# A change to a kernel

A Trainium2 kernel in Tile. Each change is traced through the code before it is run; then its result is given, and at the end why.

## The inputs

From the reference program:

~~~python
D_MODEL = 1024
BATCH = 1
SEQ = 256
DEPTH = 2
N_GROUPS = 8
GROUP_DIM = D_MODEL // 16
MIX_W = N_GROUPS * GROUP_DIM
CONF_WIDTH = 31
LRU_CONV_WIDTH = 4
LRU_C = 8.0
SHORT_CONV_WIDTH = 3
MOBA_BLOCK = 256
MOBA_TOPK = 3
MOBA_QCHUNK = 32
ROPE_THETA = 10000.0
FFN_DIM = 2816
N_EXPERTS = 8
TOP_K = 2
EXPERT_DIM = 3584
EXPERT_ROWS = 256
EPS = 1e-6
N_EVEN = (DEPTH + 1) // 2
N_ODD = DEPTH // 2
kernel_name = "hybrid_conformer_rglru_shortconv_moba_moe"
F32 = jnp.float32
~~~

The reference program's inputs, by name, type and shape:

~~~text
x: float32 [1, 256, 1024]
c: float32 [1, 1024]
e_ada_w: float32 [1, 1024, 6144]
e_ada_b: float32 [1, 6144]
e_norm_mix: float32 [1, 1024]
e_norm_ffn: float32 [1, 1024]
e_w_in: float32 [1, 1024, 2048]
e_conv_a_w: float32 [1, 31, 512]
e_conv_a_b: float32 [1, 512]
e_ln_a_g: float32 [1, 512]
e_ln_a_b: float32 [1, 512]
e_conv_b_w: float32 [1, 4, 512]
e_conv_b_b: float32 [1, 512]
e_lru_wa: float32 [1, 8, 64, 64]
e_lru_ba: float32 [1, 512]
e_lru_wx: float32 [1, 8, 64, 64]
e_lru_bx: float32 [1, 512]
e_lru_lambda: float32 [1, 512]
e_w_out: float32 [1, 1024, 1024]
e_ffn_wg: float32 [1, 1024, 2816]
e_ffn_wu: float32 [1, 1024, 2816]
e_ffn_wd: float32 [1, 2816, 1024]
o_ada_w: float32 [1, 1024, 6144]
o_ada_b: float32 [1, 6144]
o_norm_mix: float32 [1, 1024]
o_norm_ffn: float32 [1, 1024]
o_w_in: float32 [1, 1024, 3072]
o_conv_c_w: float32 [1, 3, 512]
o_q_norm: float32 [1, 64]
o_k_norm: float32 [1, 64]
o_w_out: float32 [1, 1024, 1024]
o_router_w: float32 [1, 1024, 8]
o_router_b: float32 [1, 8]
o_moe_wg: float32 [1, 8, 1024, 3584]
o_moe_wu: float32 [1, 8, 1024, 3584]
o_moe_wd: float32 [1, 8, 3584, 1024]
~~~

## The kernel

This version passes the check below. Parts that the changes do not touch are left out, as marked.

~~~python
import math
from collections import deque
from contextlib import ExitStack
import numpy as np
import concourse.bass as bass
import concourse.tile as tile
from concourse import mybir
from concourse._compat import with_exitstack
F32 = mybir.dt.float32
F32R = mybir.dt.float32r
I32 = mybir.dt.int32
AF = mybir.ActivationFunctionType
OP = mybir.AluOpType
AX = mybir.AxisListType
P = 128
T = 256
D = 1024
KB = D // P
MIX = 512
MB = MIX // P
NE = 8
# ... lines 22 to 28 left out
UNIT = 2048
# ... lines 30 to 35 left out
MIXED = (0, 1, 2, 2, 2, 3, 3, 4, 10, 12, 12)
LATE = (0, 1, 2, 3)
OWO = (2, 0, 3, 1)
def stream_plan():
    plan = []
# ... lines 41 to 44 left out
    last = [_cols("e_w_in", lo) for lo in (512, 256, 768, 1024, 1280, 1536, 1792)]
    last += [_rows("e_w_out", lo) for lo in (512, 768, 0, 256)]
    done = 0
    for i, u in enumerate(last):
        plan.append(u)
        upto = MIXED[i]
        plan += ada[done:upto]
        done = upto
    ffn = []
    for c in range(FC):
        ffn += [_cols("e_ffn_wg", 256 * c), _cols("e_ffn_wu", 256 * c)]
        if c:
            ffn.append(_rows("e_ffn_wd", 256 * (c - 1)))
    ffn.append(_rows("e_ffn_wd", 256 * (FC - 1)))
    ada = _ada("e", 5) + _ada("o", 0, 1, 2, 4, 5)
    done = 0
    for i, u in enumerate(ffn):
        plan.append(u)
        upto = min(len(ada), (i + 1) * len(ada) // (len(ffn) - 2))
        plan += ada[done:upto]
        done = upto
# ... lines 66 to 70 left out
    for i, u in enumerate(odd):
        plan.append(u)
        n = LATE.count(i)
        plan += late[:n]
        del late[:n]
    return plan + [u for e in range(NE) for u in expert_units(e)]
PIECE = ((0, 512), (512, EJ - 512))
F_TILES = [(s, c) for s in range(2) for c in range(PIECE[s][1] // 32)]
def expert_units(e):
    units = [("gu", n, e, k, s) for s in range(2) for n in ("o_moe_wg", "o_moe_wu")
             for k in range(KB)]
    return units + [("wd", "o_moe_wd", e, i) for i in range(len(F_TILES) // 2)]
UPE = len(expert_units(0))
def unit_width(u):
    return 4 * PIECE[u[4]][1] if u[0] == "gu" else UNIT
def unit_data(u, w):
    kind = u[0]
    if kind == "ada":
        _, pre, n = u
        a = w[pre + "_ada_w"][0][:, 256 * n:256 * (n + 1)]
        return a.reshape(D, 2, P).transpose(2, 1, 0).reshape(P, UNIT)
    if kind == "cols":
        _, n, lo = u
        return w[n][0][:, lo:lo + 256].reshape(KB, P, 256).transpose(1, 0, 2).reshape(P, UNIT)
    if kind == "rows":
        _, n, lo = u
        return w[n][0][lo:lo + 256].reshape(2, P, D).transpose(1, 0, 2).reshape(P, UNIT)
    if kind == "half":
        _, n, e, k, lo = u
        a = w[n][0] if e is None else w[n][0, e]
        return (a[k * P:(k + 4) * P, lo:lo + 512].reshape(4, P, 512).transpose(1, 0, 2)
                .reshape(P, UNIT))
    if kind == "gu":
        _, n, e, k, s = u
# ... lines 105 to 109 left out
    _, n, e, i = u
    return np.concatenate([w[n][0, e].reshape(4, EJ, D)[:, r:r + 32].reshape(P, D)
                           for r in (PIECE[s][0] + 32 * c for s, c in F_TILES[2 * i:2 * i + 2])],
                          axis=1)
SMALL = [("c", 8), ("e_norm_mix", 8), ("e_norm_ffn", 8), ("o_norm_mix", 8), ("o_norm_ffn", 8),
# ... lines 115 to 118 left out
         ("ident", P)]
SMALL.sort(key=lambda s: not (s[0] == "c" or s[0].startswith("e_")))
# ... lines 121 to 126 left out
NSE = min(SM_AT[n][0] for n, _ in SMALL if n[:2] == "o_")
def small_data(w):
    out = np.zeros((P, NSM), np.float32)
    for n, width in SMALL:
        lo, hi = SM_AT[n]
        if n == "ident":
# ... lines 133 to 143 left out
        else:
            v = a.reshape(a.shape[0], -1, P).transpose(2, 1, 0).reshape(P, -1)
        out[:, lo:hi] = v
    return out
def gate_data(w):
    out = np.zeros((P, 2, MB, P), np.float32)
    for i, n in enumerate(("e_lru_wa", "e_lru_wx")):
        a = np.asarray(w[n])[0]
        for h in range(8):
            b, s = divmod(h, 2)
            out[s * DH:(s + 1) * DH, i, b, s * DH:(s + 1) * DH] = a[h]
    return out.reshape(P, -1)
CONST = [("perm", P), ("below", P), ("iota", P), ("hsel", 2), ("jless", NE * NE),
# ... lines 157 to 163 left out
LASTING = ("below", "iota", "hsel", "jless")
def const_data():
# ... lines 166 to 179 left out
    put("iota", np.broadcast_to(i + 1, (P, P)))
# ... lines 181 to 185 left out
    put("mask", np.concatenate([tri, np.zeros((P, P)), tri], axis=1))
# ... lines 187 to 192 left out
def place_of(plan):
    at, n, m = [], 0, 0
    for u in plan:
        if u[0] in ("gu", "wd"):
            at.append(("moe", m))
            m += 1
        else:
            at.append(("wst", n))
            n += 1
    return at, n
WHOLE = {("e_w_in", 256 * i) for i in range(8)} | {("e_w_out", 0), ("e_w_out", 256), ("o_w_out", 0)}
PART = 512
# ... lines 205 to 212 stand in the diff
    def __init__(self, parts=None, whole=None):
        self.parts, self.whole = parts, whole
    def __getitem__(self, s):
        if self.whole is not None:
            return self.whole[:, s], None
        h, l = self.parts[s.start // PART]
        s = slice(s.start % PART, (s.stop - 1) % PART + 1)
        return h[:, s], l[:, s]
class Stream:
    def __init__(self, nc, srcs, plan, raws, hl, ring, ahead):
        self.nc, self.srcs, self.plan = nc, srcs, plan
        self.at, self.dense = place_of(plan)
        self.hl, self.ring = hl, ring
        self.slots = deque([raws] * ring)
        self.issued = self.done = 0
        self.ahead = deque()
        self.ada = None
        self.bg = deque()
# ... lines 231 to 236 stand in the diff
        self.fill()
    def finish(self):
# ... lines 239 to 255 stand in the diff
        i = self.done
        u, t = self.plan[i], self.raw.pop(i)
        if u[1] == "o_w_out":
            self.spare = None
        if u[0] == "ada":
            self.ada(u, t)
        elif (u[1], u[2]) in WHOLE:
            self.ahead.append((u, Unit(whole=t)))
        else:
            self.ahead.append((u, self.split(t)))
# ... lines 266 to 268 left out
    def part(self, t, j):
# ... lines 270 to 274 left out
        h, l = [pool.tile([P, PART], F32R, name=a, bufs=n) for a in ("wh", "wl")]
        self.nc.scalar.copy(h, t[:, j:j + PART])
        self.nc.vector.tensor_tensor(l, t[:, j:j + PART], h.bitcast(F32), op=OP.subtract)
        return h, l
    def next(self, kind):
        assert self.plan[self.done][1] == kind, (self.plan[self.done], kind)
        return self.raw.pop(self.done)
    def prefetch(self, n=None):
        n = self.look if n is None else n
        while self.done < self.dense and len(self.ahead) < n:
            self.step()
    def take(self, kind=None):
        self.prefetch()
        u, w = self.ahead.popleft()
        assert kind is None or u[1] == kind, (u, kind)
# ... lines 290 to 295 left out
def trunk(ctx: ExitStack, tc: tile.TileContext, srcs, xt, small, gates, const, out):
    nc = tc.nc
    HIGH = 3000
    keep = ctx.enter_context(tc.tile_pool(name="keep", bufs=1))
    raws = ctx.enter_context(tc.tile_pool(name="raws", bufs=RING))
    hl = ctx.enter_context(tc.tile_pool(name="hl", bufs=1))
    tiny = ctx.enter_context(tc.tile_pool(name="tiny", bufs=4))
    psum = ctx.enter_context(tc.tile_pool(name="psum", bufs=4, space=bass.MemoryType.PSUM))
    S = Stream(nc, srcs, stream_plan(), raws, hl, RING, AHEAD)
    def mm_bank(name="mm"):
        return psum.tile([P, 512], F32, name="mm")
    def acc_bank():
        return psum.tile([P, 512], F32, name="acc")
    S.spare = spare = tc.alloc_tile_pool(name="spare", bufs=1, side="right")
    early = tc.alloc_tile_pool(name="early", bufs=1, side="right")
    sm_e = early.tile([P, NSE], F32, name="sm_e")
    nc.sync.dma_start(sm_e, small[:, :NSE])
    sm_o = keep.tile([P, NSM - NSE], F32, name="sm_o")
    nc.sync.dma_start(sm_o, small[:, NSE:])
    x = keep.tile([P, KB, T], F32, name="x")
    nc.sync.dma_start(x, xt)
    S.fill()
    cst = {n: (keep if n in LASTING else early).tile([P, w], F32, name=n) for n, w in CONST}
# ... lines 319 to 321 left out
    def con(name):
        return cst[name]
    ident = col("ident", 0, P)
    ones_d = keep.tile([P, 1], F32, name="ones_d")
    nc.gpsimd.memset(ones_d, 1.0 / D)
    ones_m = keep.tile([P, 1], F32, name="ones_m")
    nc.gpsimd.memset(ones_m, 1.0 / MIX)
    ones_1 = keep.tile([P, 1], F32, name="ones_1")
    nc.gpsimd.memset(ones_1, 1.0)
    neg_1 = keep.tile([P, 1], F32, name="neg_1")
    nc.gpsimd.memset(neg_1, -1.0)
    half_1 = keep.tile([P, 1], F32, name="half_1")
    nc.gpsimd.memset(half_1, 0.5)
    eps_1 = keep.tile([P, 1], F32, name="eps_1")
    nc.gpsimd.memset(eps_1, EPS)
    tiny_1 = keep.tile([P, 1], F32, name="tiny_1")
# ... lines 338 to 343 stand in the diff
    crow = early.tile([P, D], F32, name="crow")
    for g in range(2):
        ps = psum.tile([P, 512], F32, name="mm")
        for j in range(4):
            b = 4 * g + j
            nc.tensor.matmul(ps[:, j * P:(j + 1) * P], cact[:, b:b + 1].to_broadcast([P, P]), ident,
                             start=True, stop=True)
        nc.scalar.copy(crow[:, g * 512:(g + 1) * 512], ps)
    raw_mod = {p: keep.tile([P, 48], F32, name="raw_" + p) for p in "eo"}
    def ada(u, t):
        _, pre, n = u
        for b in range(2):
            src = t[:, b * D:(b + 1) * D]
            nc.vector.scalar_tensor_tensor(src, src, 1.0, crow, op0=OP.mult, op1=OP.mult,
                                           accum_out=raw_mod[pre][:, 2 * n + b:2 * n + b + 1])
        first = pre == "e" and n < 8
        if first or n % 4 == 3:
            s = slice(2 * n if first else 2 * n - 6, 2 * n + 2)
            nc.vector.tensor_tensor(mod[pre][:, s], raw_mod[pre][:, s],
                                    col(pre + "_ada_b", s.start, s.stop - s.start), op=OP.add)
    S.ada = ada
    def mod_col(pre, s, b, n=1):
        return mod[pre][:, s * KB + b:s * KB + b + n]
    def mm3(o, wh, wl, xh, xl, first, last, skip=False):
        nc.tensor.matmul(o, wh, xh, start=first, stop=False, skip_group_check=skip)
        nc.tensor.matmul(o, wh, xl, start=False, stop=False, skip_group_check=skip)
        nc.tensor.matmul(o, wl, xh, start=False, stop=last, skip_group_check=skip)
    def split(h, l, src):
        nc.scalar.copy(h, src)
        nc.vector.tensor_tensor(l, src, h.bitcast(F32), op=OP.subtract)
        return h, l
    def proj_in(xh, xl, name, early_k=0):
        w = S.take(name)
        ps = mm_bank()
# ... lines 378 to 381 left out
        for cb, k in order:
            o = ps[:, cb * T:(cb + 1) * T]
            wh, wl = w[k * 256 + cb * P:k * 256 + (cb + 1) * P]
            if wl is None:
                nc.tensor.matmul(o, wh, xh[:, k], start=(cb == 0 and k == 0), stop=(k == KB - 1),
                                 skip_group_check=True)
            else:
                mm3(o, wh, wl, xh[:, k], xl[:, k], cb == 0 and k == 0, k == KB - 1, skip=True)
        return ps
    def proj_out(banks, yh, yl, at, name, first, last, yf=None):
        w = S.take(name)
        order = [(k, d) for k in range(2) for d in range(KB)]
        if last:
            order = [(k, d) for b in range(4) for k in range(2) for d in (2 * b, 2 * b + 1)]
        for k, d in order:
            wh, wl = w[k * D + d * P:k * D + (d + 1) * P]
            o = banks[d // 2][:, (d % 2) * T:(d % 2 + 1) * T]
            st, sp = first and k == 0 and d % 2 == 0, bool(last) and k == 1
            if wl is None:
                nc.tensor.matmul(o, wh, yf[:, k], start=st, stop=sp, skip_group_check=True)
            else:
                mm3(o, wh, wl, yh[:, at + k], yl[:, at + k], st, sp, skip=True)
            if last and k == 1 and d % 2 == 1:
                last(d // 2)
    def rstd(v, n, scale=1.0, pool=None):
        a = (pool or tiny).tile([P, 4, n], F32, name="rs%d" % n)
        nc.scalar.activation(a[:, 1], v, AF.Sqrt, bias=eps_1, scale=scale)
        nc.scalar.activation(a[:, 0], v, AF.Identity, bias=eps_1, scale=scale)
# ... lines 410 to 418 left out
        nc.vector.scalar_tensor_tensor(a[:, 2], a[:, 3], 3.0, a[:, 2], op0=OP.subtract, op1=OP.mult)
        return a[:, 2]
    def keep_warm(n, w, m):
        ps = acc_bank()
        for _ in range(n):
            nc.tensor.matmul(ps[:, :P], w, m, start=True, stop=True)
    def bcast_tokens(ps, r):
        for t in range(2):
            nc.tensor.matmul(ps[:, t * P:(t + 1) * P], r[:, t:t + 1].to_broadcast([P, P]), ident,
                             start=True, stop=True)
    class Stats:
        def __init__(self, ones, n):
            self.ps, self.ones, self.n, self.i = None, ones, n, 0
        def add(self, sq):
            if self.ps is None:
                self.ps = mm_bank()
            for t in range(2):
                nc.tensor.matmul(self.ps[:, t:t + 1], sq[:, t * P:(t + 1) * P], self.ones,
                                 start=(self.i == 0 and t == 0), stop=(self.i == self.n - 1),
                                 skip_group_check=True)
            self.i += 1
        def row(self, warm=0):
# ... lines 441 to 443 left out
            if warm:
                keep_warm(warm, r[:, 0:1].to_broadcast([P, P]), ident)
            return ps[:, :T]
    def square_block(pool, src):
        sq = pool.tile([P, T], F32, name="xr", bufs=4)
        nc.scalar.activation(sq, src, AF.Square)
        return sq
    def modulate(pool, st, pre, gname, s_sh, s_sc, lead=None, whole=False, warm=0):
# ... lines 452 to 456 left out
        hs = {}
# ... lines 458 to 462 left out
        with tc.high_priority(offset=HIGH):
            r = st
            if isinstance(st, Stats):
                with tc.high_priority(offset=HIGH):
                    r = st.row(warm)
            for b in range(KB + 2):
# ... lines 469 to 471 left out
                if b < KB:
                    h = hs[b] = hh[:, b] if whole else pool.tile([P, T], F32, name="xr", bufs=4)
                    nc.vector.tensor_tensor(h, x[:, b], r, op=OP.mult)
                    nc.scalar.activation(h, h, AF.Identity, scale=am[:, b:b + 1],
# ... lines 476 to 478 left out
                if b == 2 and not S.ahead:
                    S.prefetch(1)
                if b >= 2 and not whole:
                    c = b - 2
                    nc.vector.tensor_tensor(hlo[:, c], hs.pop(c), hh[:, c].bitcast(F32),
                                            op=OP.subtract)
        return hh, hlo, r
    class Early:
        def __init__(self, pools, pre, gname, s_sh, s_sc):
# ... lines 488 to 493 left out
            self.sh = mod_col(pre, s_sh, 0, KB).unsqueeze(2).to_broadcast([P, KB, 2])
        def add(self, d):
            nc.scalar.activation(self.h[:, d, :T], x[:, d], AF.Copy, scale=self.am[:, d:d + 1])
# ... lines 497 to 507 left out
        def end(self, pool, r):
            bias = tiny.tile([P, 2], F32, name="eb")
            rs = pool.tile([P, T], F32, name="xr", bufs=4)
            o = pool.tile([P, 2, T], F32, name="first")
# ... lines 512 to 517 left out
    def residual(banks, pre, s_g, pool, also=None, early=None):
        st = None if also else Stats(ones_d, KB)
# ... lines 520 to 524 left out
        def bank(j):
            flush()
            with tc.high_priority(offset=2 * HIGH):
                ds = (2 * j, 2 * j + 1)
# ... lines 529 to 550 left out
    with tc.tile_pool(name="ev", bufs=1) as ev:
# ... lines 552 to 557 left out
        st = Stats(ones_d, 1)
        st.add(sq[:, 0])
        st = st.row()
# ... lines 561 to 563 left out
        hh, hlo, _ = modulate(ev, st, "e", "e_norm_mix", 0, 1, lead, True)
        nc.sync.dma_start(gw, gates)
        for n, _ in CONST:
            lo, hi = C_AT[n]
            nc.sync.dma_start(cst[n], const[:, lo:hi])
        S.look = 2
# ... lines 570 to 648 left out
        for g in range(2):
            pb = proj_in(hh, hlo, "e_w_in")
# ... lines 651 to 669 left out
        for g in range(2):
# ... lines 671 to 674 left out
            if g == 0:
                for b in range(MB):
# ... lines 677 to 680 left out
                    for i in range(2):
                        nc.scalar.activation(ri[:, i, b], ps[:, i * T:(i + 1) * T], AF.Tanh,
                                             scale=0.5, bias=hb[:, 1 + i, b:b + 1])
# ... lines 684 to 692 left out
        yh = ev.tile([P, MB, T], F32R, name="hh")
        yl = ev.tile([P, MB, T], F32R, name="hlo")
# ... lines 695 to 718 left out
        for g in range(2):
            if g == 1:
                res, st = residual(banks, "e", 2, ev)
            proj_out(banks, None, None, 0, "e_w_out", False, g == 1 and res, cv[:, 2 * g:2 * g + 2])
    with tc.tile_pool(name="ff", bufs=1) as ff:
        S.look = AHEAD
        hh, hlo, _ = modulate(ff, st, "e", "e_norm_ffn", 3, 4, warm=WARM[0])
# ... lines 726 to 729 left out
        for c in range(FC):
# ... lines 731 to 735 left out
            yh = ff.tile([P, 2, T], F32R, name="yh", bufs=2)
            yl = ff.tile([P, 2, T], F32R, name="yl", bufs=2)
# ... lines 738 to 743 left out
        xp = tc.alloc_tile_pool(name="xp", bufs=1, side="right")
        first = Early(((xp, "xsh"), (xp, "xsl")), "o", "o_norm_mix", 0, 1)
        res, st = residual(banks, "e", 5, ff, early=first)
# ... lines 747 to 750 left out
    with tc.tile_pool(name="oa", bufs=1) as oa:
# ... lines 752 to 783 left out
        ps = acc_bank()
# ... lines 785 to 801 left out
        def qk_turn(b2):
            ps = acc_bank()
            src = qk[:, 2 * b2:2 * b2 + 2]
# ... lines 805 to 807 left out
            cs = con("cos")[:, None, :].to_broadcast([P, 2, T])
# ... lines 809 to 834 left out
        def conv_b(g):
            pb = proj_in(hh, hlo, "o_w_in")
            s = slice(2 * g, 2 * g + 2)
            with tc.high_priority(offset=HIGH):
                nc.vector.tensor_tensor(yc[:, s], pb.rearrange("p (b t) -> p b t", b=2), yc[:, s],
                                        op=OP.mult)
        def score(h):
            b, s = divmod(h, 2)
            r = slice(s * DH, (s + 1) * DH)
# ... lines 844 to 846 left out
            for n, k in enumerate((slice(0, P), slice(P, 384))):
                nc.vector.scalar_tensor_tensor(sc_[:, h, k], ps[:, k], rqs[:, n, h:h + 1],
                                               con("mask")[:, k], op0=OP.mult, op1=OP.add)
            nc.vector.tensor_reduce(mx[:, h, 0:1], sc_[:, h, :P], axis=AX.X, op=OP.max)
            nc.vector.tensor_reduce(mx[:, h, 1:2], sc_[:, h, P:], axis=AX.X, op=OP.max)
            nc.vector.tensor_scalar(mx[:, h], mx[:, h], -1.0, None, op0=OP.mult)
            for n, k in enumerate((slice(0, P), slice(P, 384))):
# ... lines 854 to 856 left out
            for n, k in enumerate((slice(0, P), slice(P, 384))):
                if n:
                    nc.scalar.activation(sc_[:, h, k], sc_[:, h, k], AF.Copy,
                                         scale=sums[:, h, n:n + 1])
# ... lines 861 to 863 left out
        def weigh(b):
            po = acc_bank()
            for s in range(2):
                h = 2 * b + s
                pt = mm_bank()
                for j in range(3):
                    nc.tensor.transpose(pt[:, j * P:(j + 1) * P], sc_[:, h, j * P:(j + 1) * P],
                                        ident)
# ... lines 872 to 876 left out
                nc.tensor.matmul(o, v0, pts[:, :T], start=True, stop=False, skip_group_check=True)
                nc.tensor.matmul(o[:, P:], v1, pts[:, T:], start=False, stop=True,
                                 skip_group_check=True)
            h, l = yh[:, MB + b], yl[:, MB + b]
            return (nc.scalar.copy(h, po[:, :T]),
                    nc.vector.tensor_tensor(l, po[:, :T], h.bitcast(F32), op=OP.subtract))
# ... lines 883 to 899 left out
        yh = oa.tile([P, KB, T], F32R, name="hh")
        yl = oa.tile([P, KB, T], F32R, name="hlo")
# ... lines 902 to 908 left out
        for g in range(2):
            if ("o_w_out", 256 * g) not in WHOLE:
                s = slice(2 * g, 2 * g + 2)
                split(yh[:, s], yl[:, s], yc[:, s])
# ... lines 913 to 916 left out
        more = ctx.enter_context(tc.tile_pool(name="more", bufs=MORE, side="right",
                                              reuse_waits="tile"))
        S.grow(more, MORE)
        banks = [acc_bank() for _ in range(4)]
        def o_out(g, first=False, last=False):
            yf = yc[:, 2 * g:2 * g + 2] if g < 2 else None
            proj_out(banks, yh, yl, 2 * g, "o_w_out", first, last, yf)
        for i, g in enumerate(OWO[:3]):
            o_out(g, i == 0)
        S.prefetch()
# ... lines 927 to 932 left out
        nc.vector.tensor_tensor(sw, rw, mod_col("o", 3, 0, KB).unsqueeze(2).to_broadcast([P, KB, NE]),
                                op=OP.mult)
        sr = ob.tile([P, NE], F32, name="sr")
        nc.vector.tensor_reduce(sr, sw.rearrange("p b e -> p e b"), axis=AX.X, op=OP.add)
        rb = mo_k.tile([P, NE], F32, name="rb")
        ps = mm_bank()
        nc.tensor.matmul(ps[:, :NE], one_pp, sr, start=True, stop=True)
# ... lines 940 to 942 left out
        for b in range(KB):
            nc.scalar.copy(turn_w[:, b, :P], ident)
        nc.vector.tensor_tensor(turn_w[:, :, P:], rw, am.unsqueeze(2).to_broadcast([P, KB, NE]),
# ... lines 946 to 952 left out
        def also(d):
# ... lines 954 to 959 left out
            if d + 1 in ends:
                with tc.high_priority(offset=HIGH):
                    for t in range(2):
# ... lines 963 to 966 left out
                        nc.vector.tensor_reduce(lp[:, t, g], r[:, :, P:].rearrange("p b e -> p e b"),
                                                axis=AX.X, op=OP.add)
        res, _ = residual(banks, "o", 2, oa, also)
        o_out(OWO[3], last=res)
        ob.release()
    mo = ctx.enter_context(tc.tile_pool(name="mo", bufs=1))
    hrh = mo.tile([P, 2, D], F32R, name="hrh")
    hrl = mo.tile([P, 2, D], F32R, name="hrl")
    sel = mo.tile([P, 2, NE], F32, name="sel")
# ... lines 976 to 981 stand in the diff
        rr = rstd(sums, 2, 1.0 / D)
        lg = mo.tile([P, 2, NE], F32, name="lg")
        nc.vector.tensor_reduce(lg, lp.rearrange("p t g e -> p t e g"), axis=AX.X, op=OP.add)
        for t in range(2):
            nc.vector.scalar_tensor_tensor(lg[:, t], lg[:, t], rr[:, t:t + 1], rb, op0=OP.mult,
                                           op1=OP.add)
        rests = []
        for g in range(3):
            for t in range(2):
# ... lines 991 to 993 left out
                nc.scalar.activation(hh, r[:, :, :P], AF.Copy, scale=rr[:, t:t + 1])
                rests.append((hlo, r[:, :, :P], rr[:, t:t + 1], hh.bitcast(F32)))
        rk = mo.tile([P, 2, 2, NE, NE], F32, name="hid")
        lj = lg[:, :, None, :].to_broadcast([P, 2, NE, NE])
        le = lg.unsqueeze(3).to_broadcast([P, 2, NE, NE])
        jl = con("jless").rearrange("p (e j) -> p e j", e=NE)[:, None].to_broadcast([P, 2, NE, NE])
        nc.vector.tensor_tensor(rk[:, 1], lj, le, op=OP.is_equal)
        nc.vector.tensor_tensor(rk[:, 0], lj, le, op=OP.is_gt)
        nc.vector.tensor_tensor(rk[:, 1], rk[:, 1], jl, op=OP.mult)
# ... lines 1003 to 1016 stand in the diff
        nc.vector.tensor_tensor(lg, lg, mm_[:, 0].unsqueeze(2).to_broadcast([P, 2, NE]),
                                op=OP.subtract)
        nc.scalar.activation(lg, lg, AF.Exp)
        nc.vector.tensor_tensor(lg, lg, sel, op=OP.mult)
        nc.vector.tensor_reduce(mm_[:, 1], lg, axis=AX.X, op=OP.add)
# ... lines 1022 to 1037 stand in the diff
    def phase_banks(n):
        turns[0] += 1
        return [bank_of(turns[0]) for _ in range(n)]
    def side_bank():
        return bank_of(turns[0] + 1)
    def gather_parts(ps, G, g, parts):
        n = G.shape[2]
        for part in parts:
            for j in range(2):
                b = 2 * g + j
                for t in range(2):
                    nc.tensor.matmul(ps[:, j * n:(j + 1) * n], part[:, t, b * P:(b + 1) * P],
                                     G[:, t], start=(part is hrh and t == 0 and j == 0),
                                     stop=(part is hrl and t == 1), skip_group_check=True)
    def scaled(o, ps, b, on_act=True):
        if on_act:
            nc.scalar.activation(o, ps, AF.Identity, scale=am[:, b:b + 1], bias=mod_col("o", 3, b))
        else:
            nc.vector.tensor_scalar(o, ps, am[:, b:b + 1], mod_col("o", 3, b), op0=OP.mult,
                                    op1=OP.add)
    def gather_bank(xs, G, g, ps):
        n = G.shape[2]
        gather_parts(ps, G, g, (hrh, hrl))
        for j in range(2):
            for i, (xe, cap) in enumerate(xs):
                scaled(xe(2 * g + j), ps[:, j * n + i * cap:j * n + (i + 1) * cap], 2 * g + j)
    def first_gather(G, xe):
        n = G.shape[2]
        pss = [acc_bank() for _ in range(4)]
        for g in range(4):
            gather_parts(pss[g], G, g, (hrh,))
        for g in range(4):
# ... lines 1070 to 1081 stand in the diff
        nc.scalar.copy(sc[:cap], ps[:cap, :T])
        nc.scalar.copy(ws[:cap], ps[:cap, T:T + 1])
# ... lines 1084 to 1097 stand in the diff
                                           mod_col("o", 5, b), x[:, b], op0=OP.mult,
                                           op1=OP.add)
    def turn(h, r, w):
        th = scratch("wh").bitcast(F32)
        nc.vector.transpose(th[:, :w], h.bitcast(F32)[:, :w])
        return th
    def up(pb, xe, w, width, k, name):
        for r, ps in enumerate(pb):
            for j in range(4):
                nc.tensor.matmul(ps[j * GROUP:(j + 1) * GROUP, :width],
                                 xe[:, k, r * GROUP:(r + 1) * GROUP],
                                 w[:, j * width:(j + 1) * width], start=(k == 0),
# ... lines 1110 to 1122 stand in the diff
        for c in range(3):
            nc.vector.tensor_copy(yq[c * GROUP:(c + 1) * GROUP],
# ... lines 1125 to 1130 stand in the diff
                (1, slice(256, 512), yq[:CAP])]
        for i, s, src in todo:
            nc.scalar.activation(yh[i][:, s], src, AF.Copy, scale=ws[:CAP])
        for i, s, src in todo:
            nc.vector.scalar_tensor_tensor(yl[i][:, s], src, ws[:CAP], yh[i][:, s].bitcast(F32),
# ... lines 1136 to 1176 stand in the diff
    n_wd = len(F_TILES) // 2
    for e in range(NE):
        xe, hts, hids = xes.pop(e), [{}, {}], {}
        def turned(s, r):
            hts[s][r] = turn(hids[s, r], r, PIECE[s][1])
# ... lines 1182 to 1188 stand in the diff
                    for f in other.get((e, 2 * s + i, k), ()):
                        f()
                for r, ps in enumerate(pb):
                    if i == 0:
                        h = hids[s, r] = scratch("wl")
                        nc.scalar.activation(h.bitcast(F32)[:, :width], ps[:, :width], AF.Silu)
                    else:
# ... lines 1196 to 1208 stand in the diff
        if e < NE - 1:
# ... lines 1210 to 1228 stand in the diff
    n = next(i for i in reversed(range(len(traced))) if traced[i] is mark) + 1
    queue = {}
    for i in traced[n:]:
        if str(i.engine).split(".")[-1] in PIN:
            if i.engine in queue:
                tc.add_manual_dep(i, queue[i.engine].name,
                                  mybir.DependencyInfo(mybir.DependencyClass.NoSync,
                                                       mybir.DependencyReason.DATA),
                                  reason="order")
# ... lines 1238 to 1245 stand in the diff
                t = raws.tile([P, UNIT], F32, name="raw")
                i = e * UPE + n_taken[0]
                w = unit_width(u)
                nc.sync.dma_start(t[:, :w], srcs["moe"][bass.ds(i, 1)]
                                  .rearrange("a p n -> (a p) n")[:, :w])
# ... lines 1251 to 1257 stand in the diff
            for g in range(4):
                gather_bank([(lambda b: xs[b // 4][:, b % 4 * P:(b % 4 + 1) * P], P)], G, g,
                            acc_bank())
            Gf = G.bitcast(F32)
            ps = acc_bank()
            for t in range(2):
                nc.tensor.transpose(ps[:, t * P:(t + 1) * P], Gf[:, t], ident)
            for t in range(2):
                nc.tensor.matmul(ps[:, T:T + 1], Gf[:, t], wts[:, t, 0:1], start=(t == 0),
                                 stop=(t == 1))
            sc = mo.tile([P, T], F32R, name="sc", bufs=4).bitcast(F32)
            ws = mo.tile([P, 1], F32, name="ws", bufs=4)
            nc.scalar.copy(sc, ps[:, :T])
            nc.scalar.copy(ws[:, :1], ps[:, T:T + 1])
            hid = {}
            for s in range(2):
                width = PIECE[s][1]
                for i in range(2):
                    pb = [bank_of(i) for _ in range(4)]
                    for k in range(KB):
                        w = load(units[n_taken[0]])
                        for j in range(4):
                            nc.tensor.matmul(pb[j][:, :width],
                                             xs[k // 4][:, k % 4 * P:(k % 4 + 1) * P],
                                             w[:, j * width:(j + 1) * width], start=(k == 0),
                                             stop=(k == KB - 1))
                    for j, p_ in enumerate(pb):
                        if i == 0:
                            h = hid[s, j] = scratch("wl" if s else "wh").bitcast(F32)
                            nc.scalar.activation(h[:, :width], p_[:, :width], AF.Silu)
                        else:
                            h = hid[s, j][:, :width]
                            nc.vector.tensor_tensor(h, h, p_[:, :width], op=OP.mult)
            y = [mm_bank(), mm_bank()]
            for i in range(n_wd):
                w = load(units[n_taken[0]])
                for f in range(2):
                    s, b = F_TILES[2 * i + f]
                    ps = acc_bank()
                    hc = mo.tile([P, 4, 32], F32, name="hc", bufs=2)
                    for j in range(4):
                        nc.vector.tensor_copy(hc[:, j], hid[s, j][:, b * 32:(b + 1) * 32])
                    nc.tensor.transpose(ps[:, :P], hc.rearrange("p j c -> p (j c)"), ident)
                    th = mo.tile([P, P], F32, name="tf", bufs=2)
                    nc.vector.tensor_copy(th, ps[:, :P])
                    for n in range(2):
                        nc.tensor.matmul(y[n], th, w[:, f * D + n * 512:f * D + (n + 1) * 512],
                                         start=(i == 0 and f == 0), stop=(i == n_wd - 1 and f == 1))
            yf = [scratch("wl").bitcast(F32) for _ in range(2)]
            for n in range(2):
                nc.scalar.activation(yf[n], y[n], AF.Copy, scale=ws[:, :1])
            for b in range(KB):
                ps = acc_bank()
                nc.tensor.matmul(ps[:, :T], yf[b // 4][:, b % 4 * P:(b % 4 + 1) * P], sc,
                                 start=True, stop=True)
                nc.vector.scalar_tensor_tensor(x[:, b], ps[:, :T], mod_col("o", 5, b), x[:, b],
                                               op0=OP.mult, op1=OP.add)
            for a in (pos, wts):
                t = mo.tile([P, 2, NE], F32, name="next", bufs=2)
                nc.vector.tensor_copy(t, a)
# ... lines 1318 to 1327 stand in the diff
    nc = bacc.Bacc("TRN2", target_bir_lowering=False, num_devices=1)
    _, n = place_of(stream_plan())
    shapes = {"wst": (n, P, UNIT), "moe": (NE * UPE, P, UNIT), "xt": (P, KB, T), "small": (P, NSM),
              "gates": (P, 2, MB, P), "const": (P, NCONST)}
    aps = {n: nc.dram_tensor("in_" + n, s, F32, kind="ExternalInput").ap()
           for n, s in shapes.items()}
# ... lines 1334 to 1337 left out
def arrays_of(inputs):
    w = {k: np.asarray(v) for k, v in inputs.items()}
    plan = stream_plan()
    at, n = place_of(plan)
    srcs = {"wst": np.empty((n, P, UNIT), np.float32),
            "moe": np.empty((NE * UPE, P, UNIT), np.float32)}
    for u, (name, i) in zip(plan, at):
        srcs[name][i] = unit_data(u, w)
    return {"in_wst": srcs["wst"], "in_moe": srcs["moe"],
# ... lines 1347 to 1349 left out
def kernel(**inputs):
# ... lines 1351 to 1354 left out
    return np.ascontiguousarray(o.reshape(P, KB, T).transpose(2, 1, 0)).reshape(1, T, D)
~~~

## The check

Each version is built for the chip and then run in the instruction-level simulator with its race detector on. The run must end, and the outputs must be finite and agree with the reference within bounds. A version can fail by a data race, a semaphore race, a deadlock, NaN or inf, wrong values, a read of memory that it has not written, or a refusal by the build. The simulator fills memory that was never written with NaN and refuses most reads of bytes that still belong to an earlier tile. Tile gives a tile its slot at its first write; tiles of one tag take their slots in the order in which the code first writes them, while other ready work may be reordered; a deadlock over slots is found when the kernel is built.

## Change 1, to the kernel above

~~~diff
--- before.py
+++ after.py
@@ -205,8 +205,11 @@
 RING, AHEAD, PARTS, MORE, SPARE = 10, 3, 7, 6, 2
 FINE = 4
 GROUP = 32
-NG = 3
-CAP = NG * GROUP
+NGS = (3, 3, 2, 3, 3, 2, 3, 2)
+RANKS = (0, 1, 5, 2, 3, 6, 4, 7)
+CAPS = tuple(GROUP * n for n in NGS)
+LARGE = NGS.count(3)
+CAP = 3 * GROUP
 PIN = ("PE", "DVE", "Activation")
 WARM = (6, 20)
 class Unit:
@@ -231,6 +234,7 @@
         self.look = ahead
         self.spare, self.turn = None, -1
         self.raw = {}
+        self.offs = None
     def grow(self, pool, n):
         self.slots = deque([pool] * n + list(self.slots))
         self.ring += n
@@ -239,17 +243,23 @@
         self.done += 1
         self.fill()
     def fill(self, upto=None):
-        n = min(len(self.plan), self.done + self.ring if upto is None else upto)
+        n = min(len(self.plan) if self.offs else self.dense,
+                self.done + self.ring if upto is None else upto)
         while self.issued < n:
             pool = self.slots.popleft()
             self.slots.append(pool)
             t = pool.tile([P, UNIT], F32, name="raw")
             name, i = self.at[self.issued]
+            if name == "moe":
+                at = self.offs[i // UPE] + i % UPE
+                src = self.srcs[name][bass.ds(at, 1)].rearrange("a p n -> (a p) n")
+            else:
+                src = self.srcs[name][i]
             w = unit_width(self.plan[self.issued])
             n = 1 if self.issued < len(self.plan) - FINE else 2
             for j in range(n):
                 s = slice(j * w // n, (j + 1) * w // n)
-                self.nc.sync.dma_start(t[:, s], self.srcs[name][i][:, s])
+                self.nc.sync.dma_start(t[:, s], src[:, s])
             self.raw[self.issued] = t
             self.issued += 1
     def step(self):
@@ -338,6 +348,9 @@
     nc.gpsimd.memset(tiny_1, 2.0 ** -100)
     one_pp = keep.tile([P, P], F32, name="one_pp")
     nc.gpsimd.memset(one_pp, 1.0)
+    places = keep.tile([P, NE], F32, name="places")
+    for i, r in enumerate(RANKS):
+        nc.gpsimd.memset(places[:, i:i + 1], float(r))
     cact = keep.tile([P, KB], F32, name="cact")
     nc.scalar.activation(cact, col("c", 0, KB), AF.Silu)
     mod = {p: keep.tile([P, 48], F32, name="mod_" + p) for p in "eo"}
@@ -976,6 +989,18 @@
     wts = mo.tile([P, 2, NE], F32, name="wts")
     pos = mo.tile([P, 2, NE], F32, name="pos")
     mxc = mo.tile([1, 1], I32, name="mxc")
+    posp = mo.tile([P, 2, NE], F32, name="posp")
+    wtsp = mo.tile([P, 2, NE], F32, name="wtsp")
+    offs = mo.tile([1, NE], I32, name="offs")
+    cnt = mo.tile([P, NE], F32, name="cnt")
+    rank = mo.tile([P, NE], F32, name="rank")
+    oh = mo.tile([P, NE, NE], F32, name="oh")
+    iota = con("iota")
+    def by_place(o, src, n):
+        t = mo.tile([P, 2, NE, NE], F32, name="hid")[:, :n]
+        nc.vector.tensor_tensor(t, oh[:, None].to_broadcast([P, n, NE, NE]),
+                                src.unsqueeze(2).to_broadcast([P, n, NE, NE]), op=OP.mult)
+        nc.vector.tensor_reduce(o, t, axis=AX.X, op=OP.add)
     with tc.tile_pool(name="rt", bufs=1) as rp, tc.high_priority(offset=HIGH):
         sums = rp.tile([P, 2], F32, name="sums")
         nc.vector.tensor_reduce(sums, ss, axis=AX.X, op=OP.add)
@@ -1003,14 +1028,35 @@
         nc.vector.tensor_tensor(rk[:, 0], rk[:, 0], rk[:, 1], op=OP.add)
         nc.vector.tensor_reduce(sel, rk[:, 0], axis=AX.X, op=OP.add)
         chosen = nc.vector.tensor_scalar(sel, sel, 1.5, None, op0=OP.is_lt)
-        keep_warm(WARM[1], ident, x[:, KB - 1, :P])
         pp = acc_bank()
+        for t in range(2):
+            nc.tensor.matmul(pp[:, 2 * NE:3 * NE], one_pp, sel[:, t], start=(t == 0), stop=(t == 1))
         below = con("below")
         nc.tensor.matmul(pp[:, :NE], below, sel[:, 0], start=True, stop=True)
         nc.tensor.matmul(pp[:, NE:2 * NE], below, sel[:, 1], start=True, stop=False)
         nc.tensor.matmul(pp[:, NE:2 * NE], one_pp, sel[:, 0], start=False, stop=True)
         nc.vector.scalar_tensor_tensor(pos, pp[:, :2 * NE].rearrange("p (t e) -> p t e", t=2), 1.0,
                                        sel, op0=OP.add, op1=OP.mult)
+        keep_warm(WARM[1], ident, x[:, KB - 1, :P])
+        nc.vector.tensor_copy(cnt, pp[:, 2 * NE:3 * NE])
+        key = mo.tile([P, NE], F32, name="key")
+        nc.vector.scalar_tensor_tensor(key, cnt, float(NE), iota[:, :NE], op0=OP.mult,
+                                       op1=OP.subtract)
+        t = mo.tile([P, NE, NE], F32, name="more")
+        nc.vector.tensor_tensor(t, key[:, None, :].to_broadcast([P, NE, NE]),
+                                key.unsqueeze(2).to_broadcast([P, NE, NE]), op=OP.is_gt)
+        nc.vector.tensor_reduce(rank, t, axis=AX.X, op=OP.add)
+        nc.vector.tensor_tensor(oh, rank[:, None, :].to_broadcast([P, NE, NE]),
+                                places.unsqueeze(2).to_broadcast([P, NE, NE]), op=OP.is_equal)
+        of = mo.tile([P, 1, NE], F32, name="of")
+        by_place(of, iota[:, None, :NE], 1)
+        nc.vector.tensor_scalar(offs, of[:1, 0], -1.0, float(UPE), op0=OP.add, op1=OP.mult)
+        by_place(posp, pos, 2)
+        S.offs = [nc.values_load(offs[:1, i:i + 1], engines=(mybir.EngineType.SP,), min_val=0,
+                                 max_val=(NE - 1) * UPE,
+                                 skip_runtime_bounds_check_because="an expert's first unit")
+                  for i in range(NE)]
+        S.fill()
     def weights():
         mm_ = mo.tile([P, 2, 2], F32, name="mm_")
         nc.vector.tensor_reduce(mm_[:, 0], lg, axis=AX.X, op=OP.max)
@@ -1022,16 +1068,26 @@
         nc.vector.reciprocal(mm_[:, 1], mm_[:, 1])
         nc.vector.tensor_tensor(wts, lg, mm_[:, 1].unsqueeze(2).to_broadcast([P, 2, NE]),
                                 op=OP.mult)
-    iota = con("iota")
+        by_place(wtsp, wts, 2)
     placed = []
-    def place(es, cap):
-        n = len(es)
-        G = mo.tile([P, 2, 2 * CAP], F32R, name="G")[:, :, :n * cap]
-        placed.append(nc.vector.tensor_tensor(
-            G.rearrange("p t (i s) -> p t i s", i=n),
-            iota[:, None, None, :cap].to_broadcast([P, 2, n, cap]),
-            pos[:, :, es[0]:es[0] + n].unsqueeze(3).to_broadcast([P, 2, n, cap]), op=OP.is_equal))
-        return G
+    def place(es):
+        tile_ = mo.tile([P, 2, 2 * P], F32R, name="G")
+        at, of = 0, {}
+        if NGS[es[0]] == 2 and len(es) == 2:
+            spans = [(0, 2), (P, 1)]
+            once = tile_[:, :, CAPS[es[0]]:P + CAPS[es[1]]]
+        else:
+            spans = [(0, 2 if NGS[es[0]] == 2 else 1), (CAPS[es[0]], 2)]
+            once = tile_[:, :, :sum(CAPS[e] for e in es)]
+        for e, (at, n) in zip(es, spans):
+            cap = CAPS[e]
+            n = n if NGS[e] == 2 else 1
+            of[e] = tile_[:, :, at:at + n * cap]
+            placed.append(nc.vector.tensor_tensor(
+                of[e].rearrange("p t (i s) -> p t i s", i=n),
+                iota[:, None, None, :cap].to_broadcast([P, 2, n, cap]),
+                posp[:, :, None, e:e + 1].to_broadcast([P, 2, n, cap]), op=OP.is_equal))
+        return once, of
     turns = [0]
     def bank_of(i):
         return mm_bank() if i % 2 else acc_bank()
@@ -1070,12 +1126,13 @@
             gather_parts(pss[g], G, g, (hrl,))
             for j in range(2):
                 scaled(xe[:, 2 * g + j], pss[g][:, j * n:(j + 1) * n], 2 * g + j, g % 2 == 0)
-    def back(e, G, ps, cap):
+    def back(e, G, ps):
         G = G.bitcast(F32)
+        cap = G.shape[2]
         for t in range(2):
             nc.tensor.transpose(ps[:cap, t * P:(t + 1) * P], G[:, t], ident)
         for t in range(2):
-            nc.tensor.matmul(ps[:cap, T:T + 1], G[:, t], wts[:, t, e:e + 1], start=(t == 0),
+            nc.tensor.matmul(ps[:cap, T:T + 1], G[:, t], wtsp[:, t, e:e + 1], start=(t == 0),
                              stop=(t == 1))
         sc = mo.tile([P, T], F32R, name="sc", bufs=4)
         ws = mo.tile([P, 1], F32, name="ws", bufs=4)
@@ -1084,14 +1141,19 @@
         return sc, ws
     def scratch(name):
         return hl.tile([P, PART], F32R, name=name, bufs=PARTS)
-    def scatter(g, yh, yl, sc, cap):
+    def rows_of(y, b, ng):
+        s = slice(b % 4 * P, (b % 4 + 1) * P)
+        if ng == 3:
+            return y[b // 4][:CAP, s], slice(0, CAP)
+        r = slice(b // 4 * 64, b // 4 * 64 + 64)
+        return y[0][r, s], r
+    def scatter(g, yh, yl, sc, ng):
         ps = side_bank()
         for j in range(2):
-            b = g * 2 + j
-            s = slice(b % 4 * P, (b % 4 + 1) * P)
             for w in (yh, yl):
-                nc.tensor.matmul(ps[:, j * T:(j + 1) * T], w[b // 4][:cap, s], sc[:cap],
-                                 start=(w is yh), stop=(w is yl))
+                y, r = rows_of(w, g * 2 + j, ng)
+                nc.tensor.matmul(ps[:, j * T:(j + 1) * T], y, sc[r], start=(w is yh),
+                                 stop=(w is yl))
         for j in range(2):
             b = g * 2 + j
             nc.vector.scalar_tensor_tensor(x[:, b], ps[:, j * T:(j + 1) * T],
@@ -1110,13 +1172,19 @@
                                  stop=(k == KB - 1), skip_group_check=True)
     def down_e(yb, hts, w, f, tile_, first, last, cs=range(3)):
         s, b = tile_
-        c0 = b * GROUP
+        hs = [hts[s][r][:, b * GROUP:(b + 1) * GROUP] for r in range(len(hts[s]))]
+        if len(hs) == 2:
+            for t in range(4):
+                h, r = divmod(t, 2)
+                nc.tensor.matmul(yb[0][t * GROUP:(t + 1) * GROUP], hs[r],
+                                 w[:, f * D + h * 512:f * D + (h + 1) * 512],
+                                 start=first, stop=last, skip_group_check=True)
+            return
         for c in cs:
             for t in range(4):
                 r, q = (t, c) if t < 3 else (c, 3)
                 nc.tensor.matmul(yb[c // 2][t * GROUP:(t + 1) * GROUP, c % 2 * 256:c % 2 * 256 + 256],
-                                 hts[s][r][:, c0:c0 + GROUP],
-                                 w[:, f * D + q * 256:f * D + q * 256 + 256],
+                                 hs[r], w[:, f * D + q * 256:f * D + q * 256 + 256],
                                  start=(first and c % 2 == 0), stop=last, skip_group_check=True)
     def last_quarter(yb):
         yq = mo.tile([P, 256], F32, name="yq")
@@ -1125,6 +1193,12 @@
                                   yb[c // 2][3 * GROUP:, c % 2 * 256:c % 2 * 256 + 256])
         return yq
     def expert_rows(yb, ws):
+        if len(yb) == 1:
+            yh, yl = scratch("wl"), scratch("wl")
+            nc.scalar.activation(yh, yb[0], AF.Copy, scale=ws)
+            nc.vector.scalar_tensor_tensor(yl, yb[0], ws, yh.bitcast(F32), op0=OP.mult,
+                                           op1=OP.subtract)
+            return [yh], [yl]
         yh, yl = [[scratch("wl")[:CAP] for _ in range(2)] for _ in range(2)]
         yq = last_quarter(yb)
         todo = [(0, slice(0, 512), yb[0][:CAP]), (1, slice(0, 256), yb[1][:CAP, :256]),
@@ -1136,41 +1210,45 @@
                                            op0=OP.mult, op1=OP.subtract)
         return yh, yl
     xes, bks = {}, {}
-    def x_tile():
-        return mo.tile([P, KB, CAP], F32, name="xe", bufs=3)
+    def x_tile(e):
+        return mo.tile([P, KB, CAP], F32, name="xe", bufs=3)[:, :, :CAPS[e]]
     with tc.high_priority(offset=HIGH):
-        G = place([0], CAP)
+        G, G0 = place([0])
         for i, (o, r, sc, h) in enumerate(rests):
             with tc.issue_after(chosen.ins if i < 2 else placed[-1].ins):
                 nc.vector.scalar_tensor_tensor(o, r, sc, h, op0=OP.mult, op1=OP.subtract)
-        xes[0] = x_tile()
+        xes[0] = x_tile(0)
         first_gather(G, xes[0])
     traced = nc.cur_bb.bb.instructions
     mark = traced[-1]
+    capn = mo.tile([P, 1, NE], F32, name="capn")
     def most():
-        pp = side_bank()
-        for t in range(2):
-            nc.tensor.matmul(pp[:1, :NE], ones_1, sel[:, t], start=(t == 0), stop=(t == 1))
-        nc.vector.tensor_reduce(mxc, pp[:1, :NE], axis=AX.X, op=OP.max)
+        nc.vector.tensor_scalar(capn[:, 0], rank, LARGE - 0.5, float(GROUP), op0=OP.is_lt,
+                                op1=OP.mult)
+        nc.vector.tensor_scalar(capn[:, 0], capn[:, 0], float(2 * GROUP), None, op0=OP.add)
+        over = mo.tile([1, NE], F32, name="over")
+        nc.vector.scalar_tensor_tensor(over, cnt[:1], float(CAP), capn[:1, 0], op0=OP.add,
+                                       op1=OP.subtract)
+        nc.vector.tensor_reduce(mxc, over, axis=AX.X, op=OP.max)
     other = {}
     def after(e, phase, unit, f):
         other.setdefault((e, phase, unit), []).append(f)
-    def backs(e, G, i):
-        bks[e] = back(e, G[:, :, i * CAP:(i + 1) * CAP], side_bank(), CAP)
+    def backs(e, of):
+        bks[e] = back(e, of[e], side_bank())
     def gather(e, es):
         st = {}
         def begin():
-            st["G"] = place(es, CAP)
+            st["G"], st["of"] = place(es)
             for n in es:
-                xes[n] = x_tile()
+                xes[n] = x_tile(n)
         after(e, 1, 0, begin)
         for g in range(4):
             after(e, 1, 1 + g, lambda g=g: gather_bank(
-                [(lambda b, n=n: xes[n][:, b], CAP) for n in es], st["G"], g, side_bank()))
+                [(lambda b, n=n: xes[n][:, b], CAPS[n]) for n in es], st["G"], g, side_bank()))
         for i, n in enumerate(es):
-            after(e, 1, 5 + i, lambda i=i, n=n: backs(n, st["G"], i))
+            after(e, 1, 5 + i, lambda n=n: backs(n, st["of"]))
     after(0, 0, 0, weights)
-    after(0, 0, 1, lambda: backs(0, G, 0))
+    after(0, 0, 1, lambda: backs(0, G0))
     after(0, 0, 2, most)
     for e in range(0, NE - 1, 2):
         gather(e, [n for n in (e + 1, e + 2) if n < NE])
@@ -1182,7 +1260,7 @@
         for s in range(2):
             width = PIECE[s][1]
             for i, name in enumerate(("o_moe_wg", "o_moe_wu")):
-                pb = phase_banks(NG)
+                pb = phase_banks(NGS[e])
                 for k in range(KB):
                     up(pb, xe, S.next(name), width, k, name)
                     S.finish()
@@ -1196,13 +1274,12 @@
                         h = hids[s, r].bitcast(F32)[:, :width]
                         nc.vector.tensor_tensor(h, h, ps[:, :width], op=OP.mult)
                         turned(s, r)
-        yb = phase_banks(2)
+        yb = phase_banks(NGS[e] - 1)
         for i in range(n_wd):
             w = S.next("o_moe_wd")
             end = i == n_wd - 1
-            for cs in ([0], [1], [2]) if end and e == NE - 1 else (range(3),):
-                for f in range(2):
-                    down_e(yb, hts, w, f, F_TILES[2 * i + f], i == 0 and f == 0, end and f == 1, cs)
+            for f in range(2):
+                down_e(yb, hts, w, f, F_TILES[2 * i + f], i == 0 and f == 0, end and f == 1)
             S.finish()
             for f in other.get((e, 4, i), ()):
                 f()
@@ -1210,19 +1287,18 @@
             rows_ = expert_rows(yb, bks[e][1])
             for g in range(4):
                 after(e + 1, 0, 2 + g,
-                      lambda g=g, a=rows_, b=bks[e][0]: scatter(g, *a, b, CAP))
+                      lambda g=g, a=rows_, b=bks[e][0], n=NGS[e]: scatter(g, *a, b, n))
     sc, ws = bks[NE - 1]
     sc = sc.bitcast(F32)
-    yf = [scratch("wl").bitcast(F32)[:CAP] for _ in range(2)]
-    for h in (slice(0, 256), slice(256, 512)):
-        nc.scalar.activation(yf[0][:, h], yb[0][:CAP, h], AF.Copy, scale=ws[:CAP])
-    yq = last_quarter(yb)
-    nc.scalar.activation(yf[1][:, :256], yb[1][:CAP, :256], AF.Copy, scale=ws[:CAP])
-    nc.vector.tensor_scalar(yf[1][:, 256:], yq[:CAP], ws[:CAP], None, op0=OP.mult)
+    yf = scratch("wl").bitcast(F32)
+    for b in range(4):
+        s = slice(b * P, (b + 1) * P)
+        nc.scalar.activation(yf[:, s], yb[0][:, s], AF.Copy, scale=ws)
     for b in range(KB):
+        b = b // 2 + b % 2 * 4
+        y, r = rows_of([yf], b, 2)
         ps = side_bank()
-        nc.tensor.matmul(ps[:, :T], yf[b // 4][:, b % 4 * P:(b % 4 + 1) * P], sc[:CAP], start=True,
-                         stop=True)
+        nc.tensor.matmul(ps[:, :T], y, sc[r], start=True, stop=True)
         nc.vector.scalar_tensor_tensor(x[:, b], ps[:, :T], mod_col("o", 5, b), x[:, b],
                                        op0=OP.mult, op1=OP.add)
         nc.sync.dma_start(out[:, b], x[:, b])
@@ -1238,8 +1314,11 @@
             queue[i.engine] = i
     full = nc.values_load(mxc[:1, :1], min_val=0, max_val=T,
                           skip_runtime_bounds_check_because="a count of tokens")
-    def rest(taken):
-        nc.vector.tensor_scalar(pos, pos, -float(taken), None, op0=OP.add)
+    def rest(second):
+        if second:
+            nc.vector.tensor_scalar(pos, pos, -float(P), None, op0=OP.add)
+        else:
+            nc.vector.tensor_tensor(pos, pos, capn.to_broadcast([P, 2, NE]), op=OP.subtract)
         with tc.For_i(0, NE, 1) as e:
             n_taken = [0]
             def load(u):
@@ -1251,7 +1330,7 @@
                 n_taken[0] += 1
                 return t
             units = expert_units(0)
-            G = mo.tile([P, 2, 2 * CAP], F32R, name="G")[:, :, :P]
+            G = mo.tile([P, 2, 2 * P], F32R, name="G")[:, :, :P]
             nc.vector.tensor_tensor(G, iota[:, None, :].to_broadcast([P, 2, P]),
                                     pos[:, :, 0:1].to_broadcast([P, 2, P]), op=OP.is_equal)
             xs = [scratch("wh").bitcast(F32) for _ in range(2)]
@@ -1318,10 +1397,10 @@
                 nc.vector.tensor_copy(a[:, :, :NE - 1], t[:, :, 1:])
                 nc.vector.tensor_copy(a[:, :, NE - 1:], t[:, :, :1])
     with tc.If(full > CAP):
-        rest(CAP)
+        rest(False)
         nc.sync.dma_start(out, x)
     with tc.If(full > CAP + P):
-        rest(P)
+        rest(True)
         nc.sync.dma_start(out, x)
 def build():
     import concourse.bacc as bacc
~~~

### Trace

1. Hunks, in order.
 - Constants: `NGS`, `RANKS`, `CAPS`, `LARGE` replace `NG`; `CAP` stays 96.
 - `Stream`: new `offs`; `fill` stops at `dense` until `offs` exists, then reads `moe` at a register offset.
 - New tile `places` [P, 8].
 - New `mo` tiles `posp`, `wtsp`, `offs`, `cnt`, `rank`, `oh`; helper `by_place` with tag `hid`.
 - Routing: a count in `pp[:, 16:24]`, `keep_warm` moved, then key, rank, one-hot, offsets, register loads and `S.fill()`.
 - `weights` adds `wtsp`; `place` lays out tag `G` (512 floats per partition) with spans.
 - `back`, `scatter`, `rows_of`, `down_e` and `expert_rows` gain a two-group form.
 - `x_tile(e)`, `most`, `gather`, phase bank counts, the last expert's output and `rest` follow the new sizes.

2. Stream. Can the later fill break slot order? With `offs` None, `n = min(self.dense, self.done + self.ring)`; the deque advances only per issued unit, so live units never exceed `ring`. After `S.offs` is set, `fill` goes to `done + ring`. `S.fill()` is traced after `o_out(OWO[3], last=res)`, so the readers of the dense units precede it. The offset loads depend on routing, which needs those dense units, so no cycle shows. The body of `grow` after `self.ring += n` is printed as `self.fill()`, which now issues nothing past `dense`. The line `self.issued < n` closes this.

3. Offsets. `EJ` is 3584/4 = 896, so the pieces are 512 and 384 wide, F_TILES has 16 + 12 = 28 entries, and UPE = 32 + 14 = 46. `of` holds expert + 1, so `offs` = expert * 46, at most 322, equal to `max_val`. `at = offs + i % UPE` is at most 367 of 368 rows, in bounds.

4. Counts in `pp`. PSUM's rule is that a first matmul clears the written-bits of its whole bank on its quadrants. The count pair at 16:24 finishes before `below` starts at 0:8; that group is one matmul; then 8:16 opens and closes. No group is open when another starts in issue order. `cnt` reads 16:24 after both matmuls into it. Closed by the order start/stop on those five lines.

5. Ranks. `key = 8*cnt - iota` is distinct per expert. `t[p, e, j]` is key_j > key_e, its row sum is e's rank. `oh[p, i, e]` is rank_e == RANKS[i]. Slots 0, 1, 3, 4, 6 (three groups) hold ranks 0 to 4; slots 2, 5, 7 (two groups) hold 5 to 7. `LARGE - 0.5` = 4.5 agrees. `places` is written in all eight columns before use. `by_place`'s `hid` follows `rk`, whose last read is the `sel` reduction.

6. `place`. 
 - [0]: span (0, 1), `once` 0:96.
 - [1, 2]: sizes 96 and 64; e1 at 0:96, e2 doubled at 96:224; `once` 0:160.
 - [3, 4]: 0:96 and 96:192; `once` 192 wide.
 - [5, 6]: e5 doubled at 0:128, e6 at 128:224; `once` is 64:224, width 160, so e5 takes 0:64 and e6 takes 64:160 within it.
 - [7]: 0:128, `once` 0:64.
 Every column of each `once` is written before use. The layout itself is sound.

7. Does the consumer of `once` follow those unequal sizes? `gather` passes `[(lambda b, n=n: xes[n][:, b], CAPS[n]) for n in es]` to `gather_bank`. That function is printed and lies between the hunk ending at old line 1037 and the one starting at 1070, so it is unaltered: `scaled(xe(2 * g + j), ps[:, j * n + i * cap:j * n + (i + 1) * cap], 2 * g + j)`. The start is `i * cap` with the expert's own cap, right only when all caps before it are equal to it.

8. First trip, es = [1, 2], n = 160. i = 0, cap 96: columns 0:96, right. i = 1, cap 64: columns 64:128, where e2 lies at 96:160. Expert 2's slot therefore receives e1's slots 64 to 95 and its own first 32. All these columns are written, so this reads finite wrong data. For j = 1, columns 224:288 lie inside 160:320, likewise wrong.

9. Middle trip, es = [3, 4], both caps 96, n = 192: 0:96, 96:192, and 288:384 for the second j. Correct.

10. Third trip, es = [5, 6], n = 160. `gather_parts` writes `ps[:, j * n:(j + 1) * n]`, hence 0:160 and 160:320, and nothing else of the bank. i = 1, cap 96: j = 0 reads 96:192, crossing into block j = 1; j = 1 reads 160 + 96 = 256 to 352. Columns 320:352 were not written by this tile. The bank has 512 columns, so no slice error arises, and both operands are 96 wide, so shapes agree.

11. What lies in columns 320:352? `ps` is a fresh `side_bank()` tile of tag mm or acc, reused many times before with 512-wide tiles, so those bytes belong to an earlier tile (or to none). The simulator refuses such a read. This occurs at all four g in `after(4, 1, 1 + g, ...)`, during expert 4's second phase, before any output comparison, and does not depend on data or schedule. `gather(6, [7])` has one expert, i = 0, and is fine.

12. Two-group path. `phase_banks(1)` for `yb`; `down_e` puts t = 0, 1 on partitions 0:64 with the first 512 columns and t = 2, 3 on 64:128 with the second. Each t starts its own quadrant. `rows_of` reads `y[0][r, s]` against `sc[r]`; `sc` holds both copies since `of[e]` is 128 wide, and `ws` then has 128 written rows. Both j of one `scatter` use the same row half, so no two row tiles share a bank. The last loop alternates halves but takes a bank per block.

13. Overflow. `over = cnt + 96 - capn` exceeds 96 exactly when cnt > capn, and 224 exactly when cnt > capn + 128. A rank of 5 or more has at most 512/6 = 85 tokens, giving at most 117, so `max_val=T` holds. `rest` works on unpermuted `pos` and `wts`, in agreement with `e * UPE`.

14. Weighing. Step 8's wrong values for expert 2 arise first in time but stay silent until the final comparison. Step 10's read outside what the tile wrote stops the run earlier, and it is certain. Register demand of eight live SP values cannot be settled from the printed lines. The forecast is a failure through the read of PSUM columns 320:352 in `gather_bank` for experts 5 and 6, with wrong values as the next likeliest label if that read were let through.

Verdict before the run: it reads memory that it has not written, or goes out of bounds (chance of passing: 3 in 100).

### Result

The version read memory that it had not written, or went out of bounds.

~~~text
RuntimeError: Attempt to read data for psum tensor mm_8694 (id: 200) accessed memory that's potentially conflicting with
  - mm_8007 (line 316, id: 187)
~~~

## Trying a fix

Steps 10 and 11 found it: `mm_8694` fits a `side_bank()` tile whose columns 320:352, beyond the 320 written for [5, 6], still hold `mm_8007`. `gather_bank` needs a running column offset, which also corrects expert 2 from step 8.

~~~diff
--- before.py
+++ after.py
@@ -1116,6 +1116,8 @@
         gather_parts(ps, G, g, (hrh, hrl))
         for j in range(2):
-            for i, (xe, cap) in enumerate(xs):
-                scaled(xe(2 * g + j), ps[:, j * n + i * cap:j * n + (i + 1) * cap], 2 * g + j)
+            at = j * n
+            for xe, cap in xs:
+                scaled(xe(2 * g + j), ps[:, at:at + cap], 2 * g + j)
+                at += cap
     def first_gather(G, xe):
         n = G.shape[2]
~~~

Offsets become 0 and 96 for [1, 2] and [3, 4], 0 and 64 for [5, 6], plus `j * n`, so reads end at 320, 384 and 320, exactly the written width. The overflow caller still reads 0:128 and 128:256. No tile or instruction is added. A fault in the two-group down projection, the final output or the overflow passes may have been hidden; the printed lines for them look consistent, so a pass is likely. Chance of passing: 84 in 100.

The patched version passed the check.

The run confirms that the running offset closes the refused read and that the outputs agree; the patched version was not run on a chip. It cures the fault, gives up nothing of the change and adds no order. The two removed and four added lines were tested together. The output does not show whether the overflow passes, which also call `gather_bank`, were entered. No other printed slice has the slip.

## Why change 1 failed

The rule that decides the case is that the simulator refuses most reads of bytes that still belong to an earlier tile, this one included; it comes from the check. Before the change, both experts of a gather had a cap of 96, so index times own cap equalled the sum of the caps before it. By the code's arithmetic a chip would be harmed too (not run): experts 2 and 6 would take wrong columns, some of them stale PSUM for expert 6.

The trace in hindsight. The forecast was right, and step 10 decided it. Step 11's "tag mm or acc" narrows to `mm`: `turns[0]` is 22 in expert 4's second phase, so `side_bank` takes bank 23, which is odd. Step 2 is false in "`fill` goes to `done + ring`": inside the loop `n = 1 if self.issued < len(self.plan) - FINE else 2` rebinds the bound, so each call issues at most one unit. Its conclusion about slots survives. The doubt in step 14 about register demand is settled: the patched version keeps the eight loads, was built and ran to the end.

To carry over. When a change gives packed items unequal widths, look in unchanged consumers for offsets of the form index times own width, and compare the start and end of each item's read with the columns where that item was written. A check of the last read's end alone would find the fault for [5, 6] but miss the wrong columns for [1, 2], which all lie within what was written.
